# A change to a kernel

A Trainium2 kernel in Tile for eight cores. Each change is traced through the code before it is run; then its result is given, and at the end why.

## The inputs

From the reference program:

~~~python
D_MODEL = 1024
BATCH = 1
SEQ = 512
DEPTH = 2
HEAD_DIM = 64
CONV_CH = D_MODEL // 4
CONV_WIDTH = 31
ATT_WIDTH = 3 * D_MODEL // 8
N_ATT_HEADS = ATT_WIDTH // HEAD_DIM
DILATION_PAIRS = ((128, 1), (512, 4), (2048, 16))
ATT_BLOCK = 128
ALIBI_MAX_EXP = 8.0
MASK_VALUE = -1e30
REC_WIDTH = 3 * D_MODEL // 8
REC_KEY_DIM = 64
REC_VAL_DIM = 64
N_REC_HEADS = REC_WIDTH // REC_VAL_DIM
REC_KEY_WIDTH = N_REC_HEADS * REC_KEY_DIM
REC_CHUNK = 64
F_TINY = 1e-30
MIX_WIDTH = CONV_CH + ATT_WIDTH + REC_WIDTH
IN_SPLITS = (CONV_CH, CONV_CH, ATT_WIDTH, ATT_WIDTH, ATT_WIDTH,
             REC_KEY_WIDTH, REC_KEY_WIDTH, REC_KEY_WIDTH, REC_WIDTH, REC_WIDTH)
IN_COLS = sum(IN_SPLITS)
D_FF = ((8 * D_MODEL // 3 + 127) // 128) * 128
FFN_CONV_WIDTH = 3
N_MOD = 6
EPS = 1e-6
kernel_name = "hybrid_conv_dilattn_hgrn2_encoder"
_drawn_inputs = setup_float32
def setup_float32(seed: int = 0) -> dict:
    key = jax.random.key(0)
    ks = jax.random.split(key, 18)
    f32 = jnp.float32
    D = D_MODEL
    def nrm(k, shape, scale):
        return jax.random.normal(k, shape, f32) * scale
    return {
        "x": nrm(ks[0], (BATCH, SEQ, D), 1.0),
        "c": nrm(ks[1], (BATCH, D), 1.0),
        "w_ada": nrm(ks[2], (DEPTH, D, N_MOD * D), 0.5 * D ** -0.5),
        "b_ada": nrm(ks[3], (DEPTH, N_MOD * D), 0.02),
        "norm1_w": 1.0 + nrm(ks[4], (DEPTH, D), 0.05),
        "w_in": nrm(ks[5], (DEPTH, D, IN_COLS), D ** -0.5),
        "conv_a_w": nrm(ks[6], (DEPTH, CONV_WIDTH, CONV_CH), CONV_WIDTH ** -0.5),
        "conv_a_b": nrm(ks[7], (DEPTH, CONV_CH), 0.02),
        "ln_a_w": 1.0 + nrm(ks[8], (DEPTH, CONV_CH), 0.05),
        "ln_a_b": nrm(ks[9], (DEPTH, CONV_CH), 0.02),
        "lb_gamma": nrm(ks[10], (DEPTH, 2, REC_KEY_WIDTH), 1.0),
        "rec_norm_w": 1.0 + nrm(ks[11], (DEPTH, REC_WIDTH), 0.05),
        "w_out": nrm(ks[12], (DEPTH, MIX_WIDTH, D), MIX_WIDTH ** -0.5),
        "norm2_w": 1.0 + nrm(ks[13], (DEPTH, D), 0.05),
        "w_up": nrm(ks[14], (DEPTH, D, 2 * D_FF), D ** -0.5),
        "conv_f_w": nrm(ks[15], (DEPTH, FFN_CONV_WIDTH, 2 * D_FF), FFN_CONV_WIDTH ** -0.5),
        "w_down": nrm(ks[16], (DEPTH, D_FF, D), D_FF ** -0.5),
        "final_norm_w": 1.0 + nrm(ks[17], (D,), 0.05),
    }
def setup_float32(seed=0):
    import zlib
    import numpy as np
    out = dict(_drawn_inputs(seed))
    spreads = {}
    factors = {'norm1_w': 3.777,
     'conv_a_b': 8.0,
     'ln_a_w': 21.875,
     'ln_a_b': 49.546,
     'lb_gamma': 4.865,
     'rec_norm_w': 6.388,
     'norm2_w': 8.0}
    for name, (base, spread) in spreads.items():
        noise = np.random.default_rng([zlib.crc32(name.encode()), seed]).standard_normal(out[name].shape)
        drawn = base * np.exp(spread * noise) if base else spread * noise
        out[name] = __import__('jax').numpy.asarray(drawn.astype(out[name].dtype))
    for name, factor in factors.items():
        out[name] = (out[name] * factor).astype(out[name].dtype)
    return out
def setup_inputs():
    return {k: jnp.asarray(v).astype(jnp.bfloat16) for k, v in setup_float32(0).items()}
~~~

## The kernel

This version passes the check below. Parts that the changes do not touch are left out, as marked.

~~~python
import contextlib
import numpy as np
import ml_dtypes
import concourse.bass as bass
from concourse import mybir
F32 = mybir.dt.float32
BF = mybir.dt.bfloat16
A = mybir.ActivationFunctionType
O = mybir.AluOpType
AX = mybir.AxisListType
GROUPS = [list(range(8))]
LEVELS = (1, 2, 4, 8, 16, 32, 64)
MASKED = LEVELS[:-1]
EPS = 1e-6
VECS = ("convp.E", "qa.A")
MODS = ("psT.E", "Sv0.D")
YS = ((0, 3), (3, 5), (5, 7), (7, 8))
LNEXP = "natural_log_exp_and_others"
ORDER = (
    "hs.D Gms.P Phi.A oFms.D Plo.A kklo.A Pta.D projC.E sqs.A Pts.D kkhi.A Gc.P qn.D ka.A kkm.D qnc.P qq1.D qq2.D "
    "convp.E Q0.D Kh1.P qa.A Pn0.D knc.P gsg.A Q1.D G1.D gc.A Pn1.D psQ0.E Kh2.P Q2.D cvsg.A pss0.E TAB.A psQ1.E "
    "L0.D G2.P projV.E Am01.D Kh3.P Pn2.D Pe0.A Am00.D G3.P Q3.D av.D Kh4.P Pn3.D pss2.E taps.E L1.D VI.A G4.P "
# ... lines 23 to 30 left out
def input_shard_spec():
    sh = ("core_a", "core_b", "hbm")
    return {"c": (None, sh), "w_ada": (None, sh, None)}
def _consts():
    c = np.zeros((128, 128 * 3 + 64 * len(MASKED)), np.float32)
    c[:, 0:128] = np.eye(128)
    c[:, 128:256] = np.eye(128)[::-1]
    c[0:64, 256:320] = 1.0 / 64
    c[64:128, 320:384] = 1.0 / 64
    s = np.arange(128)[:, None]
    t = np.arange(64)[None, :]
    for i, h in enumerate(MASKED):
        c[:, 384 + 64 * i : 448 + 64 * i] = (s // (2 * h) == t // h) & (s % (2 * h) < h)
    return c.astype(ml_dtypes.bfloat16)
def _alibi():
    p = np.arange(128)[:, None]
    j = np.arange(896)[None, :]
    d = np.abs(p - j + 384)
    cnt = (d <= 64).astype(np.int64) + ((d % 4 == 0) & (d <= 256)) + ((d % 16 == 0) & (d <= 1024))
    out = np.zeros((8, 128, 896), np.float32)
    for c in range(8):
        h = c % 6
        slope = np.float32(2.0 ** (-8.0 * (h + 1) / 6))
        out[c] = np.where(cnt > 0, slope * d - np.log(np.maximum(cnt, 1)), 1e30)
    return out
class Core:
# ... lines 57 to 68 left out
    def t(self, name, dt=BF, p=128, tag=None, cols=512):
        return self.sb.tile([p, cols], dt, name=name, tag=tag or name)
    def eng(self, e):
        return {"D": self.nc.vector, "P": self.nc.gpsimd}[e]
    def copy(self, e, out, in_, **kw):
        if e == "A":
            self.k.act(out, in_, A.Copy, **kw)
        else:
            self.eng(e).tensor_copy(out, in_)
    def bank(self, dt, name, tag="bank"):
        return self.k.bank(dt, name, tag)
    @staticmethod
    def rev(ap):
        return ap[:, ::-1]
    def osl(self, u0):
        half = u0 // 256
        return slice(64 * half, 64 * half + 64), u0 - 256 * half
    def warm(self, n):
        for _ in range(n):
            self.k.mm(self.oF[:, 256:384], self.k.ident, self.k.cst[:, 0:128], False, False)
    def projV(self, e):
        self.psVI = self.bank(F32, "psVI", "att")
        for a in range(4):
            for k in range(8):
                self.k.mm(self.psVI[:, 128 * a : 128 * a + 128], self.k.hpA[:, k, 16 + 128 * a : 144 + 128 * a],
                          self.k.W[:, k, 6:8, :].rearrange("p a b -> p (a b)"), a == 0 and k == 0, k == 7)
    def projC(self, e):
        self.psC = self.bank(F32, "psC", "att")
        for k in range(8):
            self.k.mm(self.psC[:], self.k.W[:, k, 2:4, :].rearrange("p a b -> p (a b)"), self.k.hpA[:, k, 16:528], k == 0, k == 7)
    def Plo(self, e):
        self.k.act(self.P_[self.lo, :], self.psA[self.lo, :], A.Sigmoid)
    def Phi(self, e):
        self.k.act(self.P_[self.hi, :], self.rev(self.psA[self.hi, :]), A.Sigmoid)
    def kkhi(self, e):
        self.k.act(self.kk[self.hi, :], self.rev(self.psA[self.hi, :]), A.Sigmoid, scale=-1.0)
    def kklo(self, e):
        self.k.act(self.kk[self.lo, :], self.psA[self.lo, :], A.Sigmoid, scale=-1.0)
    def sqs(self, e):
        self.sq = self.sb.tile([128, 512], F32, name="sqr", tag="L", bufs=3)
        self.k.act(self.sq[self.hi, :], self.psD[self.hi, :], A.Sigmoid)
    def gsg(self, e):
        self.gsg_ = self.t("gsg")
        self.k.act(self.gsg_[self.hi, :], self.psC[self.hi, :], A.Sigmoid)
    def gc(self, e):
        self.gc_ = self.t("gc")
        self.k.act(self.gc_[self.hi, :], self.psC[self.hi, :], A.Copy, scale=self.k.V2[self.hi, 12 + self.l : 13 + self.l])
    def TAB(self, e):
        self.k.table(LNEXP)
    def Pta(self, e):
        if self.l == 1:
            if e == "A":
                self.k.act(self.P_[:], self.P_[:], A.Identity, scale=self.k.oml[:], bias=self.k.lb[:])
            else:
                self.nc.vector.tensor_scalar(self.P_[:], self.P_[:], self.k.oml[:], self.k.lb[:], O.mult, O.add)
    def Pts(self, e):
        self.nc.vector.tensor_scalar(self.P_[:], self.P_[:], 1e-30, None, O.max)
    def kkm(self, e):
        if self.l == 1:
            self.nc.vector.tensor_scalar(self.kk[:], self.kk[:], self.k.oml[:], None, O.mult)
    def knbm(self, e):
        self.copy(e, self.knb_[self.hi, :], self.rev(self.kk[self.hi, :]))
    def Gms(self, e):
        self.nc.gpsimd.memset(self.G_[:], 1.0)
    def Gc(self, e):
        v = lambda t: t[:].rearrange("p (b two) -> p b two", two=2)
        self.nc.gpsimd.tensor_copy(v(self.G_)[:, :, 0], v(self.P_)[:, :, 1])
    def qn(self, e):
        self.nc.vector.tensor_tensor(self.qn_[self.hi, :], self.sq[self.hi, :], self.psD[self.hi, :], O.mult)
    def qq(self, e, which):
        if which == 1:
            self.nc.vector.tensor_copy(self.qq_[self.lo, :], self.qn_[self.hi, :])
        else:
            self.nc.vector.tensor_copy(self.qq_[self.hi, :], self.rev(self.qn_[self.hi, :]))
    def qnc(self, e):
        self.copy(e, self.qn_[self.lo, :], self.qn_[self.hi, :])
    def knc(self, e):
        self.copy(e, self.knb_[self.lo, :], self.kk[self.lo, :])
    def ka(self, e):
        self.ka_ = self.t("ka", p=64)
        self.copy(e, self.ka_[:], self.psD[self.lo, :])
    def qa(self, e):
        self.qa_ = self.t("qa", p=64)
        self.copy(e, self.qa_[:], self.psC[self.lo, :], scale=-0.125)
    def VI(self, e):
        self.VI_ = self.sb.tile([128, 4, 128], BF, name="VI", tag="VI")
        self.copy(e, self.VI_[:].rearrange("p a c -> p (a c)"), self.psVI[:])
    def psR(self, e):
        self.psR_ = self.bank(F32, "psR")
        for a in range(4):
            self.k.mm(self.psR_[:, 64 * a : 64 * a + 64], self.k.J, self.VI_[:, 3 - a, 64:128], True, True)
    def Vr(self, e):
        self.Vr_ = self.sb.tile([128, 4, 64], BF, name="Vr", tag="Vr")
        self.copy(e, self.Vr_[:].rearrange("p a c -> p (a c)"), self.psR_[:, 0:256])
    def V(self, d):
        return self.VI_[:, :, 64:128] if d == 0 else self.Vr_[:]
    def hs(self, e):
        self.hs_ = self.sb.tile([128, 8, 94], BF, name="hs", tag="hs")
        self.nc.vector.tensor_copy(self.hs_[:], self.k.hpA[:, :, bass.ds(1 + 64 * self.k.pid, 94)])
    def convp(self, e):
        self.psconv = self.bank(F32, "psconv")
        for m in (2, 3, 0, 1):
            for k in range(8):
                self.k.mm(self.psconv[:, 96 * m : 96 * m + 94], self.k.Wc[:, k, 128 * m : 128 * m + 128], self.hs_[:, k, :], k == 0, k == 7)
    def cvsg(self, e):
        self.cvsg_ = self.sb.tile([128, 2, 94], F32, name="cvsg", tag="cvsg")
        v = self.psconv[:, 0:384].rearrange("p (m t) -> p m t", t=96)
        self.k.act(self.cvsg_[:], v[:, 2:4, 0:94], A.Sigmoid)
    def av(self, e):
        self.av_ = self.sb.tile([128, 2, 94], BF, name="av", tag="av")
        v = self.psconv[:, 0:384].rearrange("p (m t) -> p m t", t=96)
        self.nc.vector.tensor_tensor(self.av_[:], v[:, 0:2, 0:94], self.cvsg_[:], O.mult)
    def taps(self, e):
        self.pstap = self.bank(F32, "pstap")
        for h in range(2):
            for t in range(31):
                self.k.mm(self.pstap[:, 64 * h : 64 * h + 64], self.k.diag[:, h, t, :], self.av_[:, h, t : t + 64], t == 0, t == 30)
    def cvy(self, e):
        self.y = self.sb.tile([128, 2, 64], F32, name="cvy", tag="cvy")
        for h in range(2):
            self.k.act(self.y[:, h, :], self.pstap[:, 64 * h : 64 * h + 64], A.Identity, bias=self.k.V2[:, 2 * self.l + h : 1 + 2 * self.l + h])
    def pm(self, e, which):
        if which == 1:
            self.pmt = self.bank(F32, "pm")
        src = self.y if which == 1 else self.y2
        for h in range(2):
            self.k.mm(self.pmt[:, 64 * (which - 1) : 64 * which], self.k.ones256[:], src[:, h, :], h == 0, h == 1)
    def cvc(self, e):
        self.yc = self.sb.tile([128, 2, 64], F32, name="cvc", tag="cvc")
        self.nc.vector.tensor_tensor(self.yc[:], self.y[:], self.pmt[:, 0:64].unsqueeze(1).to_broadcast([128, 2, 64]), O.subtract)
    def cv(self, e, which):
        self.y2 = self.sb.tile([128, 2, 64], F32, name="cv2", tag="cv2")
        self.k.act(self.y2[:], self.yc[:], A.Square)
    def cvr(self, e):
        self.cvr_ = self.sb.tile([128, 64], F32, name="cvr", tag="cvr")
        self.k.act(self.cvr_[:], self.pmt[:, 64:128], A.Ln, bias=self.k.eps[:])
        self.k.act(self.cvr_[:], self.cvr_[:], A.Exp, scale=-0.5)
    def cvd(self, e):
        self.nc.vector.tensor_tensor(self.yc[:], self.yc[:], self.cvr_[:].unsqueeze(1).to_broadcast([128, 2, 64]), O.mult)
    def cvaff(self, e):
        for h in range(2):
            w, b = (self.k.V2[:, c + 2 * self.l + h : c + 1 + 2 * self.l + h] for c in (4, 8))
            if e == "A":
                self.k.act(self.yc[:, h, :], self.yc[:, h, :], A.Identity, scale=w, bias=b)
            else:
                self.nc.vector.tensor_scalar(self.yc[:, h, :], self.yc[:, h, :], w, b, O.mult, O.add)
    def cvmax(self, e):
        self.e_ = self.sb.tile([128, 2, 64], F32, name="cve", tag="cve")
        self.nc.vector.tensor_scalar(self.e_[:], self.yc[:], -40.0, None, O.max)
    def cve(self, e):
        self.k.act(self.e_[:], self.e_[:], A.Exp, scale=-1.0)
        self.k.act(self.e_[:], self.e_[:], A.Ln, bias=1.0)
        self.k.act(self.e_[:], self.e_[:], A.Exp, scale=-1.0)
    def aT(self, e):
        self.aT_ = self.sb.tile([128, 2, 64], BF, name="aT", tag="aT")
        self.nc.vector.tensor_tensor(self.aT_[:], self.yc[:], self.e_[:], O.mult)
    def psQ(self, e, q):
        self.psQt[q] = self.bank(F32, "psQ", "att")
        self.k.mm(self.psQt[q][:], self.qa_[:, 128 * q : 128 * q + 128], self.ka_[:], True, True)
    def L(self, e, q):
        L = self.Lt[q] = self.sb.tile([128, 512], F32, name="L", tag="L", bufs=3)
        mx = self.mx[q] = self.sb.tile([128, 3], F32, name="mx", tag="mx", bufs=4)
        off = 384 - 128 * q
        self.nc.vector.tensor_tensor_reduce(out=L[:], in0=self.psQt[q][:], in1=self.k.alibi[:, off : off + 512], scale=1.0, scalar=3e38,
                                            op0=O.add, op1=O.min, accum_out=mx[:, 0:1])
    def Pe(self, e, q):
        self.Pt[q] = self.sb.tile([128, 512], BF, name="Pe", tag="Pe", bufs=2)
        self.k.act(self.Pt[q][:], self.Lt[q][:], A.Exp, scale=-1.0, bias=self.mx[q][:, 0:1], accum_out=self.mx[q][:, 1:2])
    def dg(self, e, q):
        self.dgt[q] = self.sb.tile([128, 128], BF, name="dg", tag="dg", bufs=2)
        mx = self.mx[q]
        self.nc.vector.reciprocal(mx[:, 2:3], mx[:, 1:2])
        self.nc.vector.tensor_scalar(self.dgt[q][:], self.k.ident, mx[:, 2:3], None, O.mult)
    def psP(self, e, q):
        self.psPt[q] = self.bank(F32, "psP", "att")
        for b in range(4):
            self.k.mm(self.psPt[q][:, 128 * b : 128 * b + 128], self.Pt[q][:, 128 * b : 128 * b + 128], self.dgt[q][:], True, True)
    def PT(self, e, q):
        self.PTt[q] = self.sb.tile([128, 512], BF, name="PT", tag="PT", bufs=2)
        self.copy(e, self.PTt[q][:], self.psPt[q][:])
    def psO(self, e, q):
        if self.psOt is None:
            self.psOt = self.bank(F32, "psO", "att")
        for b in range(4):
            self.k.mm(self.psOt[0:64, 128 * q : 128 * q + 128], self.VI_[:, b, 0:64], self.PTt[q][:, 128 * b : 128 * b + 128], b == 0, b == 3)
    def mixA(self, e):
        self.mixt()
        self.copy(e, self.mixT[self.lo, :], self.psOt[self.lo, :])
    def mixt(self):
        if not hasattr(self, "mixT"):
            self.mixT = self.t("mixT")
    def oFms(self, e):
        self.oF = self.bank(F32, "oF", "oF")
        self.nc.vector.memset(self.oF[:, 0:384], 0.0)
    def psd(self, e):
        self.psdt = self.bank(F32, "psd")
        for a in range(4):
            c = slice(128 * a, 128 * a + 128)
            self.k.mm(self.psdt[:, c], self.knb_[:, c], self.qn_[:, c], True, True)
    def Ad(self, e):
        self.Adt = self.t("Ad")
        v = lambda t: t[:].rearrange("p (a t) -> p a t", a=4)
        self.nc.vector.tensor_tensor(v(self.Adt), v(self.psdt), self.k.dmask.unsqueeze(1).to_broadcast([128, 4, 128]), O.mult)
    def Ado(self, e):
        for a in range(4):
            ps_, c0 = self.osl(128 * a)
            self.k.mm(self.oF[ps_, c0 : c0 + 128], self.V(0)[:, a, :], self.Adt[:, 128 * a : 128 * a + 128], False, False)
    def half(self, t, i, which):
        return t[:].rearrange("p (b two h) -> p b two h", two=2, h=LEVELS[i])[:, :, which, :]
    def Q(self, e, i):
        Q = self.Qt[i] = self.sb.tile([128, 256], BF, name="Q", tag="Q", bufs=7)
        self.eng(e).tensor_tensor(Q[:].rearrange("p (b h) -> p b h", h=LEVELS[i]), self.half(self.qq_, i, 1), self.half(self.P_, i, 1), O.mult)
    def Kh(self, e, i):
        self.eng(e).tensor_tensor(self.half(self.k.Kh[LEVELS[i]], i, 0), self.half(self.kk, i, 0), self.half(self.G_, i, 0), O.mult)
    def G(self, e, i):
        h = LEVELS[i]
        g = self.half(self.G_, i, 0)
        self.eng(e).tensor_tensor(g, g, self.half(self.P_, i, 1)[:, :, h - 1 : h].to_broadcast([128, 256 // h, h]), O.mult)
    def Pn(self, e, i):
        h = LEVELS[i]
        p = self.half(self.P_, i, 1)
        self.eng(e).tensor_tensor(p, p, self.half(self.P_, i, 0)[:, :, h - 1 : h].to_broadcast([128, 256 // h, h]), O.mult)
    def pss(self, e, i):
        Kh, Q = (self.kk if i == 0 else self.k.Kh[LEVELS[i]]), self.Qt[i]
        for d in range(2):
            self.psst[i, d] = self.bank(F32, "pss")
        for a in range(4):
            for d, rows in enumerate(self.rows):
                self.k.mm(self.psst[i, d][:, 64 * a : 64 * a + 64], Kh[rows, 128 * a : 128 * a + 128], Q[rows, 64 * a : 64 * a + 64], True, True)
    def Am(self, e, i, d):
        Am = self.A_[i, d] = self.sb.tile([128, 4, 64], BF, name="Am", tag="Am", bufs=6)
        sc = self.psst[i, d][:, 0:256].rearrange("p (x t) -> p x t", x=4)
        if LEVELS[i] == LEVELS[-1]:
            self.copy(e, Am[:], sc)
        else:
            self.nc.vector.tensor_tensor(Am[:], sc, self.k.lmask[i].unsqueeze(1).to_broadcast([128, 4, 64]), O.mult)
    def PV(self, e, i, d):
        h = LEVELS[i]
        for a in range(4):
            ps_, c0 = self.osl(128 * (a if d == 0 else 3 - a))
            oap = self.oF[ps_, c0 : c0 + 128].rearrange("p (b two h) -> p b two h", two=2, h=h)[:, :, 1 - d, :]
            rhs = self.A_[i, d][:, a, :]
            self.k.mm(oap, self.V(d)[:, a, :], rhs if d == 0 else self.rev(rhs), False, False)
    def KE(self, e):
        self.KEt = self.t("KE", cols=384)
        self.eng(e).tensor_tensor(self.KEt[:], self.kk[:, 0:384], self.G_[:, 0:384], O.mult)
    def psT(self, e):
        self.psTt = self.bank(BF, "psT")
        for a in range(3):
            self.nc.tensor.transpose(self.psTt[:, 128 * a : 128 * a + 128], self.KEt[:, 128 * a : 128 * a + 128], self.k.ident)
    def KT(self, e):
        self.KTt = self.t("KT", cols=384)
        self.copy(e, self.KTt[:], self.psTt[:, 0:384])
    def psS(self, e):
        self.psSt = self.bank(F32, "psS")
        for a in range(3):
            for d, rows in enumerate(self.rows):
                self.k.mm(self.psSt[rows, 64 * a : 64 * a + 64], self.KTt[:, 128 * a + 64 * d : 128 * a + 64 * d + 64], self.V(d)[:, a, :], True, True)
        self.Svt = self.sb.tile([128, 3, 64], F32, name="Sv", tag="Sv")
        self.Sbt = self.sb.tile([128, 3, 64], BF, name="Sb", tag="Sb")
    def Sv(self, e, a):
        u = self.psSt[:, 64 * a : 64 * a + 64]
        if a == 0:
            self.nc.vector.tensor_copy(self.Svt[:, 0, :], u)
        else:
            self.nc.vector.scalar_tensor_tensor(self.Svt[:, a, :], self.Svt[:, a - 1, :], self.P_[:, 128 * a + 127 : 128 * a + 128], u, O.mult, O.add)
    def Sb(self, e, a):
        self.copy(e, self.Sbt[:, a, :], self.Svt[:, a, :])
    def Qz(self, e, d):
        r = self.rows[d]
        self.eng(e).tensor_tensor(self.k.Qz[d][r, 128:512], self.qq_[r, 128:512], self.P_[r, 128:512], O.mult)
    def st(self, e, a):
        c = a + 1
        for d in range(2):
            ps_, c0 = self.osl(128 * (c if d == 0 else 3 - c))
            rhs = self.k.Qz[d][:, 128 * c : 128 * c + 128]
            self.k.mm(self.oF[ps_, c0 : c0 + 128], self.Sbt[:, a, :], rhs if d == 0 else self.rev(rhs), False, False)
    def gg(self, e):
        self.ggt = self.t("gg", cols=256)
        for i, rows in enumerate(self.rows):
            c = slice(256 * i, 256 * i + 256)
            self.eng(e).tensor_tensor(self.ggt[rows, :], self.gc_[self.hi, c], self.gsg_[self.hi, c], O.mult)
    def o(self, e, which):
        self.o2t = self.t("o2", cols=256)
        self.k.act(self.o2t[:], self.oF[:, 0:256], A.Square)
    def psN(self, e):
        self.psNt = self.bank(F32, "psN")
        self.psn_mm = self.k.mm(self.psNt[:, 0:256], self.k.ones64, self.o2t[:], True, True)
    def og(self, e):
        self.ogt = self.t("og", tag="ogb", cols=256)
        self.nc.vector.tensor_tensor(self.ogt[:], self.oF[:, 0:256], self.ggt[:], O.mult)
    def rr(self, e):
        self.rrt = self.t("rr", F32, cols=256)
        self.k.act(self.rrt[:], self.psNt[:, 0:256], A.Ln, bias=self.k.eps[:])
    def rb(self, e):
        self.rbt = self.t("rb", tag="rb", cols=256)
        self.k.act(self.rbt[:], self.rrt[:], A.Exp, scale=-0.5)
    def mix(self, e):
        self.mixt()
        for i, rows in enumerate(self.rows):
            self.nc.vector.tensor_tensor(self.mixT[self.hi, 256 * i : 256 * i + 256], self.ogt[rows, :], self.rbt[rows, :], O.mult)
class K:
    def __init__(self, tc, ins, outs):
        self.tc, self.nc, self.ins, self.out = tc, tc.nc, ins, outs[0]
        self.wl = []
        self.table_now = None
        self.table_users = []
    def nosync(self, later, earlier):
        self.tc.add_manual_dep(
            later.ins, earlier.ins.name,
            mybir.DependencyInfo(mybir.DependencyClass.NoSync, mybir.DependencyReason.DATA), reason="order")
    def table(self, which):
        t = self.nc.scalar.preload_act_table_set(which) if isinstance(which, str) else self.nc.scalar.preload_act_table(which)
        for u in self.table_users:
            self.nosync(t, u)
        if self.table_now is not None and not self.table_users:
            self.nosync(t, self.table_now)
        self.table_now, self.table_users = t, []
    def act(self, out, in_, func, **kw):
        a = self.nc.scalar.activation(out, in_, func, **kw)
        if func in (A.Ln, A.Exp, A.Sigmoid, A.Gelu):
            self.nosync(a, self.table_now)
            self.table_users.append(a)
        return a
    def wload(self, out, in_, depth=4, after=None):
        d = self.nc.sync.dma_start(out=out, in_=in_)
        if after is not None:
            self.tc.add_manual_dep(
                d.ins, after.ins.name,
                mybir.DependencyInfo(mybir.DependencyClass.Sync, mybir.DependencyReason.DATA), reason="gate")
        if self.wl:
            self.nosync(d, self.wl[-1])
        if len(self.wl) >= depth:
            self.tc.add_manual_dep(
                d.ins, self.wl[-depth].ins.name,
                mybir.DependencyInfo(mybir.DependencyClass.Sync, mybir.DependencyReason.DATA), reason="pace")
        self.wl.append(d)
        return d
    def mm(self, out, lhsT, rhs, start, stop, **kw):
        return self.nc.tensor.matmul(out, lhsT, rhs, start=start, stop=stop, skip_group_check=True, **kw)
    def bank(self, dt=F32, name="bank", tag="bank"):
        return self.pp.tile([128, 512 if dt == F32 else 1024], dt, name=name, tag=tag, bufs={"bank": 4, "att": 3, "oF": 1}[tag])
    def warm(self, ps, n, after, cols=512):
        for _ in range(n):
            m = self.mm(ps[:, 0:cols], self.ident, self.cst[:, 0:cols], True, True)
            self.nosync(m, after)
        return m
    def ag(self, outs, ins, pattern):
        tc = self.tc
        with tc.collective(replica_groups=GROUPS, shared_outs=outs, sems=len(outs)) as cc:
            for o, i, s in zip(outs, ins, cc.sems):
                cc.remote_dma_broadcast_einops(o, i, remote_sem=s, repeat=pattern)
            for o, s in zip(outs, cc.sems):
                cc.wait_inc(s, 16, acquire=[o])
    def run(self):
        tc, nc = self.tc, self.nc
        with tc.sbuf_pool(name="sb", bufs=1) as sb, tc.psum_pool(name="ps", bufs=1) as pp:
            self.sb, self.pp = sb, pp
            self.body()
    def body(self):
        self.startup()
        for l in range(2):
            self.mixer(l)
            self.ffn(l)
        self.final()
    def startup(self):
        tc, nc, sb, ins = self.tc, self.nc, self.sb, self.ins
        pid = nc.partition_id()
        self.pid = pid
        self.head = pid % 6
        self.table(LNEXP)
        c_sb = sb.tile([128, 1], BF, name="c_sb")
        nc.sync.dma_start(out=c_sb[:], in_=ins["c"].rearrange("o p -> p o"))
        v3 = sb.tile([124, 128], BF, name="v3")
        nc.scalar.dma_start(out=v3[:], in_=ins["conv_a_w"].rearrange("l t (h p) -> (l t h) p", p=128))
        cst = sb.tile([128, 128 * 3 + 64 * len(MASKED)], BF, name="cst")
        cdram = nc.inline_tensor(_consts(), name="cst_tab")
        nc.scalar.dma_start(out=cst[:], in_=cdram[:])
        self.wada = sb.tile([128, 6144], BF, name="wada")
        self.wload(self.wada[:, 0:1024], ins["w_ada"][0, :, 0:1024], 6)
        self.wload(self.wada[:, 1024:2048], ins["w_ada"][0, :, 1024:2048], 6)
        v1 = sb.tile([128, 128], BF, name="v1")
# ... lines 451 to 457 left out
        xs = sb.tile([128, 4, 1024], BF, name="xs", tag="WU")
# ... lines 459 to 461 left out
        v2 = sb.tile([16, 128], BF, name="v2")
# ... lines 463 to 470 left out
        xo = sb.tile([64, 1024], BF, name="xo", tag="K32b")
        self.wload(xo[:], ins["x"][0, bass.ds(64 * pid, 64), :])
        v4 = sb.tile([22, 352], BF, name="v4")
        wf = ins["conv_f_w"].rearrange("l t c -> (l t) c")
        nc.sync.dma_start(out=v4[0:6, :], in_=wf[:, bass.ds(352 * pid, 352)])
        self.alibi = sb.tile([128, 896], F32, name="alibi")
# ... lines 477 to 486 left out
        self.eps = sb.tile([128, 1], F32, name="eps")
        nc.vector.memset(self.eps[:], EPS)
        self.onesk = sb.tile([128, 128], BF, name="onesk")
        nc.vector.memset(self.onesk[:], 1.0 / 1024)
        self.ones256 = sb.tile([128, 128], F32, name="ones256")
        nc.vector.memset(self.ones256[:], 1.0 / 256)
        self.hpA = sb.tile([128, 8, 544], BF, name="hpA")
        nc.gpsimd.memset(self.hpA[:, :, 0:16], 0.0)
        nc.gpsimd.memset(self.hpA[:, :, 528:544], 0.0)
        self.Qz = [sb.tile([128, 512], BF, name=f"Qz{d}") for d in range(2)]
        nc.gpsimd.memset(self.Qz[0][64:128, :], 0.0)
        nc.gpsimd.memset(self.Qz[1][0:64, :], 0.0)
        self.Kh = {}
        for h in LEVELS[1:]:
            self.Kh[h] = sb.tile([128, 512], BF, name=f"Kh{h}")
            nc.gpsimd.memset(self.Kh[h][:], 0.0)
        sg = sb.tile([128, 1], F32, name="csg")
        nc.vector.tensor_scalar(sg[:], c_sb[:], -80.0, None, O.max)
        self.act(sg[:], sg[:], A.Exp, scale=-1.0)
        nc.vector.tensor_scalar(sg[:], sg[:], 1.0, None, O.add)
        nc.vector.reciprocal(sg[:], sg[:])
        cond = sb.tile([128, 1], BF, name="cond")
        nc.vector.tensor_tensor(cond[:], sg[:], c_sb[:], O.mult)
        self.cond = cond
        self.mods = [sb.tile([128, 48], F32, name=f"mod{l}") for l in range(2)]
        vt3 = self.bank(BF, "vt3", "bank")
        nc.tensor.transpose(vt3[:, 0:124], v3[:], self.ident[0:124, 0:124])
        self.V3 = sb.tile([128, 124], BF, name="V3")
        nc.vector.tensor_copy(self.V3[:], vt3[:, 0:124])
        self.build_diag(0)
        self.V1 = sb.tile([128, 128], F32, name="V1")
        part = self.mod_copy(self.mod_mms(0, 0, 16), 0, 0, 16)
        mall = sb.tile([128, 8, 16], F32, name="mall0a")
# ... lines 520 to 527 left out
        ssq = sb.tile([128, 4], F32, name="ssq")
        lnv = sb.tile([128, 4], F32, name="lnv")
        rst = sb.tile([128, 4], F32, name="rst")
        xn = sb.tile([128, 4, 1024], BF, name="xn", tag="WO")
        xts = [self.bank(BF, f"xt{i}", "bank" if i % 2 else "att") for i in range(4)]
        for a in range(4):
            c = slice(a, a + 1)
            junk = sb.tile([128, 1024], BF, name="junk", tag="L", bufs=3)
            if a == 3:
                s2 = sb.tile([128, 1], F32, name="ssq2")
                self.act(junk[:, 0:512], xs[:, a, 0:512], A.Square, accum_out=ssq[:, c])
                nc.vector.tensor_tensor_reduce(out=junk[:, 512:1024], in0=xs[:, a, 512:1024], in1=xs[:, a, 512:1024], scale=1.0, scalar=0.0,
                                               op0=O.mult, op1=O.add, accum_out=s2[:])
                nc.vector.tensor_tensor(ssq[:, c], ssq[:, c], s2[:], O.add)
            elif a != 1:
                self.act(junk[:], xs[:, a, :], A.Square, accum_out=ssq[:, c])
            else:
                nc.vector.tensor_tensor_reduce(out=junk[:], in0=xs[:, a, :], in1=xs[:, a, :], scale=1.0, scalar=0.0,
                                               op0=O.mult, op1=O.add, accum_out=ssq[:, c])
            self.act(lnv[:, c], ssq[:, c], A.Ln, scale=1.0 / 1024, bias=self.eps[:])
            self.act(rst[:, c], lnv[:, c], A.Exp, scale=-0.5)
            x = nc.vector.tensor_scalar(xn[:, a, :], xs[:, a, :], rst[:, c], None, O.mult)
            if a == 1:
# ... lines 551 to 553 left out
            for k in range(8):
                nc.tensor.transpose(xts[k // 2][:, 512 * (k % 2) + 128 * a : 512 * (k % 2) + 128 * a + 128],
                                    xn[:, a, 128 * k : 128 * k + 128], self.ident)
        self.table(A.Sigmoid)
        self.mod_add(0, 0, 16)
        s1, b1 = self.scale_shift(0, 0)
        for k in (0, 2, 1, 3, 4, 6, 5, 7):
            src = xts[k // 2][:, 512 * (k % 2) : 512 * (k % 2) + 512]
            dst = self.hpA[:, k, 16:528]
            if k not in (2, 3, 5):
                nc.vector.tensor_scalar(dst, src, s1[:, k : k + 1], b1[:, k : k + 1], O.mult, O.add)
            else:
                self.act(dst, src, A.Identity, scale=s1[:, k : k + 1], bias=b1[:, k : k + 1])
        self.late_vectors = (xo, v2, v4)
    def vectors(self, stage):
        nc, sb = self.nc, self.sb
        if stage == 0:
            self.vt2 = self.bank(BF, "vt2", "att")
            nc.tensor.transpose(self.vt2[:, 0:16], self.late_vectors[1][:], self.ident[0:16, 0:16])
        else:
            self.V2 = sb.tile([128, 16], F32, name="V2")
            nc.vector.tensor_copy(self.V2[:], self.vt2[:, 0:16])
    def bounds(self):
        gd = self.sb.tile([128, 1], F32, name="gd")
        self.nc.vector.tensor_tensor(gd[:], self.V4[:, 0, 21:22], self.V4[:, 0, 20:21], O.subtract)
        self.lb = self.sb.tile([128, 1], F32, name="lb")
        self.oml = self.sb.tile([128, 1], F32, name="oml")
        self.act(self.lb[:], gd[:], A.Sigmoid)
        self.act(self.oml[:], gd[:], A.Sigmoid, scale=-1.0)
    def own_residual(self, after, summed):
        nc, sb = self.nc, self.sb
# ... lines 585 to 593 left out
        self.xT = sb.tile([128, 8, 64], F32, name="xT")
        x = nc.vector.tensor_copy(self.xT[:].rearrange("p k t -> p (k t)"), xot[:, 0:512])
        self.nosync(x, summed)
        self.V4 = sb.tile([128, 3, 22], F32, name="V4")
# ... lines 598 to 601 left out
    def build_diag(self, l, after=None):
        nc, sb = self.nc, self.sb
        self.diag = sb.tile([128, 2, 31, 128], BF, name="diag", tag="diag")
        w = self.V3[:, 62 * l : 62 * l + 62].rearrange("p (t h) -> p h t", h=2)
        for h in range(2):
            for t0 in range(0, 31, 8):
                n = min(8, 31 - t0)
                d = nc.gpsimd.affine_select(out=self.diag[:, h, t0 : t0 + n, :], in_=w[:, h, t0 : t0 + n].unsqueeze(2).to_broadcast([128, n, 128]),
                                            pattern=[[0, n], [-1, 128]], compare_op=O.is_equal, fill=0.0, base=0, channel_multiplier=1)
                if after is not None:
                    self.nosync(d, after)
    def load_win(self, l, after=None):
        ins, sb = self.ins, self.sb
        w = ins["w_in"][l].rearrange("(k p) c -> p k c", p=128)
        self.W = sb.tile([128, 8, 8, 64], BF, name="W", tag="W")
        for slot, j in enumerate((4, 5, 0, 7, 1, 3, 2, 6)):
            self.wload(self.W[:, :, slot, :], w[:, :, bass.ds(512 + 384 * j + 64 * self.head, 64)], 6 if l == 0 else 4,
                       after=after if slot == 0 else None)
    def load_conv(self, l, after=None, depth=4, between=(None,) * 4):
        ins, sb = self.ins, self.sb
        w = ins["w_in"][l].rearrange("(k p) c -> p k c", p=128)
        self.Wc = sb.tile([128, 8, 512], BF, name="Wc", tag="Wc")
        for q in range(4):
            self.wload(self.Wc[:, 2 * q : 2 * q + 2, :], w[:, 2 * q : 2 * q + 2, 0:512], depth, after=after if q == 0 else None)
            if between[q]:
                between[q]()
    def load_wout(self, l, after=None):
        ins, sb = self.ins, self.sb
        self.WO = sb.tile([128, 6, 1024], BF, name="WO", tag="WO")
        self.WOa = sb.tile([128, 2, 1024], BF, name="WOa", tag="WOa")
        for part in range(2):
            src = ins["w_out"][l, 256 + 384 * part : 640 + 384 * part, :].rearrange("(r p) c -> p r c", p=64)
            for q in range(3):
                self.wload(self.WO[64 * part : 64 * part + 64, 2 * q : 2 * q + 2, :], src[:, 2 * q : 2 * q + 2, :], after=after if part == 0 and q == 0 else None)
        for q in range(2):
            self.wload(self.WOa[:, q, :], ins["w_out"][l, 128 * q : 128 * q + 128, :])
    def load_up(self, l):
        ins, sb = self.ins, self.sb
        self.WU = sb.tile([128, 8, 2, 352], BF, name="WU", tag="WU")
        w = ins["w_up"][l].rearrange("(k p) c -> p k c", p=128)
        for q in range(4):
            for g in range(2):
                self.wload(self.WU[:, 2 * q : 2 * q + 2, g, :], w[:, 2 * q : 2 * q + 2, bass.ds(2816 * g + 352 * self.pid, 352)])
    def load_down(self, l, i, rs=range(8), after=None):
        ins, sb = self.ins, self.sb
        if i == 0 and rs[0] == 0:
            self.WD = sb.tile([128, 8, 3, 1024], BF, name="WD", tag="WD")
        n = (128, 128, 96)[i]
        for r in rs:
            r0 = 352 * r + 128 * i
            self.wload(self.WD[0:n, r, i, :], ins["w_down"][l, r0 : r0 + n, :], after=after if r == rs[0] else None)
    def mod_mms(self, l, g0, g1, after=None, ps=None):
        nc, sb = self.nc, self.sb
        c = g0 if ps is not None else 0
        ps = self.bank(F32, "modps") if ps is None else ps
        for i in range(c, c + g1 - g0):
            g = g0 + i - c
            self.mod_mm = self.mm(ps[:, i : i + 1], self.wada[:, 128 * g : 128 * g + 128], self.cond[:], True, True)
            if after is not None:
                self.nosync(self.mod_mm, after)
        return ps
    def mod_copy(self, ps, l, g0, g1):
        n = g1 - g0
        part = self.sb.tile([128, n], F32, name=f"mpart{l}_{g0}")
        self.nc.vector.tensor_copy(part[:], ps[:, 0:n])
        return part
    def mod_reduce(self, allp, l, g0, g1):
        return self.nc.vector.tensor_reduce(self.mods[l][:, g0:g1], allp[:].rearrange("p r g -> p g r"), AX.X, O.add)
    def mod_add(self, l, g0, g1):
        m = self.mods[l]
        return self.nc.vector.tensor_tensor(m[:, g0:g1], m[:, g0:g1], self.V1[:, 48 * l + g0 : 48 * l + g1], O.add)
    def mod_sum(self, allp, l, g0, g1):
        self.mod_reduce(allp, l, g0, g1)
        return self.mod_add(l, g0, g1)
    def scale_shift(self, l, which):
        nc, sb = self.nc, self.sb
        m = self.mods[l]
        base = 24 * which
        s = sb.tile([128, 8], F32, name=f"sc{l}{which}")
        nw = self.V1[:, 96 + 16 * which + 8 * l : 104 + 16 * which + 8 * l]
        nc.vector.scalar_tensor_tensor(s[:], m[:, base + 8 : base + 16], 1.0, nw, O.add, O.mult)
        return s, m[:, base : base + 8]
    def rstd_own(self, l, fill=None):
        nc, sb = self.nc, self.sb
        sq = sb.tile([128, 8, 64], BF, name="sq", tag="Q32")
        ms = self.bank(F32, "ms")
        for k0, k1 in YS:
            self.act(sq[:, k0:k1, :], self.xT[:, k0:k1, :], A.Square)
            if fill and k0 < 7:
                fill(k0 // 2)
            for k in range(k0, k1):
                m = self.mm(ms[:, 0:64], self.onesk[:], sq[:, k, :], k == 0, k == 7)
                if fill:
                    self.nosync(m, self.mod_mm)
                self.last_ms = m
        r = sb.tile([128, 64], F32, name="rstd", tag="rstd")
        self.act(r[:], ms[:, 0:64], A.Ln, bias=self.eps[:])
        self.act(r[:], r[:], A.Exp, scale=-0.5)
        return r
    def norm_gather(self, l, which, fill=None):
        nc, sb = self.nc, self.sb
        s, b = self.scale_shift(l, which)
        r = self.rstd_own(l, fill)
        xs = sb.tile([128, 8, 64], F32, name="xsr", tag="G")
        for g in range(2):
            ks = slice(4 * g, 4 * g + 4)
            x = nc.vector.tensor_tensor(xs[:, ks, :], self.xT[:, ks, :], s[:, ks].unsqueeze(2).to_broadcast([128, 4, 64]), O.mult)
            self.nosync(x, self.last_res)
        hown = sb.tile([128, 8, 64], BF, name="hown", tag="Ad")
        prev = None
        for g in range(4):
            ks = slice(2 * g, 2 * g + 2)
            x = nc.vector.tensor_tensor(xs[:, ks, :], xs[:, ks, :], r[:].unsqueeze(1).to_broadcast([128, 2, 64]), O.mult)
            if prev is not None:
                self.nosync(x, prev)
            prev = x
            bb = b[:, ks].unsqueeze(2).to_broadcast([128, 2, 64])
            last = (nc.gpsimd if g in (1, 3) else nc.vector).tensor_tensor(hown[:, ks, :], xs[:, ks, :], bb, O.add)
            if g in (0, 2):
                prev = last
        self.last_pool = last
        dst = self.hpA[:, :, 16:528]
        outs = [dst[:, 2 * g : 2 * g + 2, :].rearrange("p k (r f) -> p k r f", r=8) for g in range(4)]
        self.ag(outs, [hown[:, 2 * g : 2 * g + 2, :] for g in range(4)], "R p k f -> S p k R f")
        return self.last_ms
    def residual(self, ys, gate):
        nc, sb = self.nc, self.sb
        for (k0, k1), y in zip(YS, ys):
            for k in range(k0, k1):
                x = self.xT[:, k, :]
                self.last_res = nc.vector.scalar_tensor_tensor(x, y[:, 64 * (k - k0) : 64 * (k - k0) + 64], gate[:, k : k + 1], x, O.mult, O.add)
    def mixer(self, l):
        tc, nc, sb, pp = self.tc, self.nc, self.sb, self.pp
        hp = self.hpA
        H = lambda k: hp[:, k, 16:528]
        psA, psD = (self.bank(F32, n) for n in ("psA", "psD"))
        W = self.W
        if l == 1:
            self.warm(psA, 10, self.last_ms)
        groups = ((psA, 0), (psD, 4))
        if l == 0:
            order = [(groups["AD".index(g)], (int(k),)) for g, k in zip("AAAAAAAADDDDDDDD", "0214365702143657")]
        else:
            order = [(groups["AD".index(g)], range(2 * q, 2 * q + 2)) for g, q in zip("ADAAADDD", (0, 0, 1, 2, 3, 1, 2, 3))]
        for (ps, sl), ks in order:
            for k in ks:
                last = self.mm(ps[:], W[:, k, sl : sl + 2, :].rearrange("p a b -> p (a b)"), H(k), k == 0, k == 7)
                if l == 1 and k == 3 and sl == 0:
                    self.load_conv(1, last)
                    self.load_wout(1)
                    self.load_up(1)
                    self.load_down(1, 0)
        if l == 0:
            self.load_wout(0)
            self.load_up(0)
        if l == 1:
            self.bounds()
        rx = sb.tile([128, 8, 64], BF, name="rx", tag="rx")
        core = Core(self, l, psA, psD)
        E = mybir.EngineType
        with tc.manual_schedule(engines={E.PE, E.DVE, E.Activation, E.Pool}):
            for tok in ORDER:
                name, eng = tok.split(".")
                if name.startswith("warm"):
                    core.warm(int(name[4:]))
                    continue
                if l == 0 and tok in VECS:
                    self.vectors(VECS.index(tok))
                if l == 0 and tok == MODS[0]:
                    mps = self.mod_mms(0, 16, 48)
                if l == 0 and tok == MODS[1]:
                    part = self.mod_copy(mps, 0, 16, 48)
                    mod = sb.tile([128, 8, 32], F32, name="mall0b")
                    block = contextlib.ExitStack()
                    cc = block.enter_context(tc.collective(replica_groups=GROUPS, shared_outs=[mod[:], rx[:]], sems=2))
                    cc.remote_dma_broadcast_einops(mod[:], part[:], remote_sem=cc.sems[1], repeat="R p f -> S p R f")
                f = getattr(core, name.rstrip("0123456789"))
                f(eng, *[int(ch) for ch in name[len(name.rstrip("0123456789")) :]])
        if l == 0:
            for q in range(6):
                self.wload(self.wada[:, 1024 * q : 1024 * q + 1024], self.ins["w_ada"][1, :, 1024 * q : 1024 * q + 1024])
        mixT, self.aT, self.psn_mm = core.mixT, core.aT_, core.psn_mm
        if l == 1:
            block = contextlib.ExitStack()
            cc = block.enter_context(tc.collective(replica_groups=GROUPS, shared_outs=[rx[:]], sems=1))
        cc.remote_dma_broadcast_einops(rx[:], mixT[:].rearrange("p (s f) -> p s f", s=8), remote_sem=cc.sems[0], rearrange="R p S f -> S p R f")
        if l == 0:
            cc.wait_inc(cc.sems[1], 16, acquire=[mod[:]])
        cc.wait_inc(cc.sems[0], 16, acquire=[rx[:]])
        block.close()
        ys = [self.bank(F32, f"y{i}") for i in range(4)]
        for (k0, k1), y in zip(YS, ys):
            for m in range(k0, k1):
                for h in range(2):
                    last = self.mm(y[:, 64 * (m - k0) : 64 * (m - k0) + 64], self.WOa[:, h, 128 * m : 128 * m + 128], self.aT[:, h, :], m == k0 and h == 0, False)
        if l == 0:
            summed = self.mod_sum(mod, 0, 16, 48)
            held = self.own_residual(last, summed)
            self.load_down(0, 0, range(6), held)
        self.warm(self.bank(F32, "wm", "att"), 3, last)
        for (k0, k1), y in zip(YS, ys):
            for m in range(k0, k1):
                for r in range(6):
                    self.last_y = self.mm(y[:, 64 * (m - k0) : 64 * (m - k0) + 64], self.WO[:, r, 128 * m : 128 * m + 128], rx[:, r, :], False, r == 5)
        self.residual(ys, self.mods[l][:, 16:24])
    def ffn(self, l):
        tc, nc, sb = self.tc, self.nc, self.sb
        fill = None
        if l == 0:
            self.last_ms = self.last_y
            mps = self.bank(F32, "modps")
            fill = lambda q: self.mod_mms(1, 12 * q, 12 * q + 12, self.last_ms, mps)
        self.norm_gather(l, 1, fill)
        if l == 0:
            self.mod_mms(1, 36, 48, self.last_ms, mps)
            part = self.mod_copy(mps, 1, 0, 48)
        self.table(A.Gelu)
        if l == 0:
            self.build_diag(1, self.last_pool)
        W, hp = self.WU, self.hpA
        TN = (128, 128, 96)
        def up(i, g, ks, c0, c1, ps):
            for k in ks:
                m = self.mm(ps[0 : TN[i], 0 : c1 - c0], W[:, k, g, 128 * i : 128 * i + TN[i]], hp[:, k, 16 + c0 : 16 + c1], k == 0, k == 7)
            return m
        def conv(i, g, c0, c1, p0, ps, u):
            n = TN[i]
            w = lambda t: self.V4[0:n, i, 6 * g + 3 * l + t : 6 * g + 3 * l + t + 1]
            a = self.act(u[0:n, :], ps[0:n, c0 - p0 : c1 - p0], A.Copy, scale=w(1))
            if i == 2 and c0 + g == 0:
                self.nosync(a, self.gelu)
            a0, b1 = max(c0, 1), min(c1, 511)
            t = nc.vector.scalar_tensor_tensor(u[0:n, a0 - c0 :], ps[0:n, a0 - 1 - p0 : c1 - 1 - p0], w(0), u[0:n, a0 - c0 :], O.mult, O.add)
            t2 = nc.vector.scalar_tensor_tensor(u[0:n, 0 : b1 - c0], ps[0:n, c0 + 1 - p0 : b1 + 1 - p0], w(2), u[0:n, 0 : b1 - c0], O.mult, O.add)
            if i == 2:
                self.nosync(t, self.tap)
                self.nosync(t2, self.tap)
            else:
                self.tap = t2
        def gate_mult(i, c0, c1, ac, ug, uv):
            n = TN[i]
            gl = sb.tile([128, c1 - c0], BF, name="gl", tag="Pe", bufs=2)
            self.gelu = self.act(gl[0:n, :], ug[0:n, :], A.Gelu)
            (nc.gpsimd if i < 2 else nc.vector).tensor_tensor(ac[0:n, c0:c1], gl[0:n, :], uv[0:n, :], O.mult)
        rxs = [sb.tile([128, 8, 64], BF, name=f"rf{i}", tag=("kk", "qq", "qn")[i]) for i in range(3)]
        outs = [rx[0:n] for rx, n in zip(rxs, TN)]
        if l == 0:
            mall = sb.tile([128, 8, 48], F32, name="mall1")
            outs.append(mall[:])
        block = contextlib.ExitStack()
        cc = block.enter_context(tc.collective(replica_groups=GROUPS, shared_outs=outs, sems=len(outs)))
        for i in range(3):
            ac = sb.tile([128, 512], BF, name="ac", tag="PT", bufs=2)
            if i < 2:
                pss = [self.bank(F32, "psu", ("bank", "att")[g]) for g in range(2)]
                if i == 0:
                    self.warm(pss[1], 7, self.last_ms if l else self.mod_mm)
                for q in range(4) if i == 0 else (None,):
                    for g in (1, 0):
                        last = up(i, g, range(8) if q is None else range(2 * q, 2 * q + 2), 0, 512, pss[g])
                        if q == 0 and g == 1:
                            hold = last
                if i == 0:
                    if l == 0:
                        self.load_down(0, 0, range(6, 8), hold)
                        hold = None
                    self.load_down(l, 1, range(8), hold)
                    self.load_down(l, 2)
                us = [None, None]
                for g in (1, 0):
                    us[g] = sb.tile([128, 512], F32, name="u", tag="L", bufs=3)
                    conv(i, g, 0, 512, 0, pss[g], us[g])
                gate_mult(i, 0, 512, ac, us[0], us[1])
            else:
                halves = ((0, 320, 0, 321), (320, 512, 319, 512))
                pss = {}
                for h, (c0, c1, p0, p1) in enumerate(halves):
                    for g in (1, 0):
                        pss[h, g] = self.bank(F32, "psu", ("bank", "att")[g])
                        last = up(i, g, range(8), p0, p1, pss[h, g])
                for h, (c0, c1, p0, p1) in enumerate(halves):
                    us = [sb.tile([128, c1 - c0], F32, name="uh", tag=f"uh{h}{g}") for g in range(2)]
                    for g in (1, 0):
                        conv(i, g, c0, c1, p0, pss[h, g], us[g])
                    gate_mult(i, c0, c1, ac, us[0], us[1])
            if i == 2:
                cc.wait_inc(cc.sems[0], 16, acquire=[outs[0]])
            cc.remote_dma_broadcast_einops(outs[i], ac[0 : TN[i], :].rearrange("p (s f) -> p s f", s=8), remote_sem=cc.sems[i],
                                           rearrange="R p S f -> S p R f")
            if l == 0 and i == 0:
                cc.remote_dma_broadcast_einops(mall[:], part[:], remote_sem=cc.sems[3], repeat="R p f -> S p R f")
        self.table(LNEXP)
        ys = [self.bank(F32, f"yd{i}", ("oF", "bank", "bank", "att")[i]) for i in range(4)]
        def down(i):
            n = TN[i]
            for (k0, k1), y in zip(YS, ys):
                for m in range(k0, k1):
                    for r in range(8):
                        d = self.mm(y[:, 64 * (m - k0) : 64 * (m - k0) + 64], self.WD[0:n, r, i, 128 * m : 128 * m + 128], rxs[i][0:n, r, :],
                                    i == 0 and r == 0 and m == k0, i == 2 and r == 7)
                        if m == 0 and r == 0:
                            first = d
            return first, d
        down(0)
        for o, sem in list(zip(outs, cc.sems))[1:]:
            cc.wait_inc(sem, 16, acquire=[o])
        block.close()
        first, _ = down(1)
        if l == 0:
            self.load_win(1, first)
        down(2)
        if l == 0:
            self.mod_sum(mall, 1, 0, 48)
        self.residual(ys, self.mods[l][:, 40:48])
        if l == 0:
            self.norm_gather(1, 0)
            self.table(A.Sigmoid)
    def final(self):
        tc, nc, sb = self.tc, self.nc, self.sb
        ms = self.bank(F32, "ms")
        xw = sb.tile([128, 8, 64], BF, name="xw", tag="Ad")
        sq = sb.tile([128, 8, 64], BF, name="sq", tag="Q32")
        pts = [self.bank(BF, f"pt{g}", "att") for g in range(2)]
        def turn(q):
            for k in range(*YS[q]):
                g, c = divmod(k, 4)
                t = nc.tensor.transpose(pts[g][0:64, 128 * c : 128 * c + 128], xw[:, k, :], self.ident)
                self.nosync(t, last)
        for q, (k0, k1) in enumerate(YS):
            ks = slice(k0, k1)
            eng = nc.vector if q == 3 else nc.gpsimd
            x = eng.tensor_tensor(xw[:, ks, :], self.xT[:, ks, :], self.V4[:, 0, 12 + k0 : 12 + k1].unsqueeze(2).to_broadcast([128, k1 - k0, 64]), O.mult)
            if q == 3:
                self.nosync(x, self.last_res)
            self.act(sq[:, ks, :], self.xT[:, ks, :], A.Square)
            for k in range(k0, k1):
                last = self.mm(ms[0:64, 0:1], sq[:, k, :], self.onesk[:, 0:1], k == 0, k == 7)
            if q:
                turn(q - 1)
        turn(3)
        r = sb.tile([64, 1], F32, name="rfin")
        self.act(r[:], ms[0:64, 0:1], A.Ln, bias=self.eps[0:64, :])
        self.act(r[:], r[:], A.Exp, scale=-0.5)
        fo = [sb.tile([64, 512], BF, name=f"fo{g}", tag=("Pe", "PT")[g], bufs=2) for g in range(2)]
        fa = [sb.tile([64, 8, 512], BF, name=f"fa{g}", tag=("W", "Wc")[g]) for g in range(2)]
        nc.vector.tensor_scalar(fo[0][:], pts[0][0:64, 0:512], r[:], None, O.mult)
        self.act(fo[1][:], pts[1][0:64, 0:512], A.Copy, scale=r[:])
        self.ag([f[:] for f in fa], [f[:] for f in fo], "R p f -> S p R f")
        for g in range(2):
            nc.sync.dma_start(out=self.out[0][:, 512 * g : 512 * g + 512].rearrange("(r p) f -> p r f", p=64), in_=fa[g][:])
def kernel(tc, ins, outs):
    K(tc, ins, outs).run()
~~~

## The check

Each version is built for the chip and then run in the instruction-level simulator with its race detector on. The run must end, and the outputs must be finite and agree with the reference within bounds. A version can fail by a data race, a semaphore race, a deadlock, NaN or inf, wrong values, a read of memory that it has not written, or a refusal by the build. The simulator fills memory that was never written with NaN and refuses most reads of bytes that still belong to an earlier tile. Tile gives a tile its slot at its first write; tiles of one tag take their slots in the order in which the code first writes them, while other ready work may be reordered; a deadlock over slots is found when the kernel is built. The race detector takes semaphore waits and drains, with what follows from them, as order. Queue order serves between TensorE's matmuls and transposes, except in the row-tile case below; on another engine it does not order a compute instruction's write after an earlier compute instruction's read, whatever the distance. It also counts as data races, when nothing orders them, two engines on one PSUM bank and 32-partition quadrant, reads included; two matmuls from different row tiles of one tiling mode into one bank and quadrant; and two Pool instructions in which different Q7 cores both read or both write the same 16 partitions, the cores being counted from each operand's start partition. A wait on an engine's compute instruction covers its earlier compute instructions. Most reads of SBUF or PSUM bytes last written under another tensor's name are refused, padding included.

## Change 1, to the kernel above

~~~diff
--- before.py
+++ after.py
@@ -386,7 +386,7 @@
         self.table_now, self.table_users = t, []
     def act(self, out, in_, func, **kw):
         a = self.nc.scalar.activation(out, in_, func, **kw)
-        if func in (A.Ln, A.Exp, A.Sigmoid, A.Gelu):
+        if func in (A.Ln, A.Exp, A.Sigmoid, A.Gelu, A.Abs_reciprocal_sqrt):
             self.nosync(a, self.table_now)
             self.table_users.append(a)
         return a
@@ -695,8 +695,7 @@
                     self.nosync(m, self.mod_mm)
                 self.last_ms = m
         r = sb.tile([128, 64], F32, name="rstd", tag="rstd")
-        self.act(r[:], ms[:, 0:64], A.Ln, bias=self.eps[:])
-        self.act(r[:], r[:], A.Exp, scale=-0.5)
+        self.act(r[:], ms[:, 0:64], A.Abs_reciprocal_sqrt, bias=self.eps[:])
         return r
     def norm_gather(self, l, which, fill=None):
         nc, sb = self.nc, self.sb
@@ -789,6 +788,7 @@
             cc.wait_inc(cc.sems[1], 16, acquire=[mod[:]])
         cc.wait_inc(cc.sems[0], 16, acquire=[rx[:]])
         block.close()
+        self.table(A.Abs_reciprocal_sqrt)
         ys = [self.bank(F32, f"y{i}") for i in range(4)]
         for (k0, k1), y in zip(YS, ys):
             for m in range(k0, k1):
@@ -890,7 +890,7 @@
                                            rearrange="R p S f -> S p R f")
             if l == 0 and i == 0:
                 cc.remote_dma_broadcast_einops(mall[:], part[:], remote_sem=cc.sems[3], repeat="R p f -> S p R f")
-        self.table(LNEXP)
+        self.table(A.Abs_reciprocal_sqrt)
         ys = [self.bank(F32, f"yd{i}", ("oF", "bank", "bank", "att")[i]) for i in range(4)]
         def down(i):
             n = TN[i]
@@ -940,8 +940,7 @@
                 turn(q - 1)
         turn(3)
         r = sb.tile([64, 1], F32, name="rfin")
-        self.act(r[:], ms[0:64, 0:1], A.Ln, bias=self.eps[0:64, :])
-        self.act(r[:], r[:], A.Exp, scale=-0.5)
+        self.act(r[:], ms[0:64, 0:1], A.Abs_reciprocal_sqrt, bias=self.eps[0:64, :])
         fo = [sb.tile([64, 512], BF, name=f"fo{g}", tag=("Pe", "PT")[g], bufs=2) for g in range(2)]
         fa = [sb.tile([64, 8, 512], BF, name=f"fa{g}", tag=("W", "Wc")[g]) for g in range(2)]
         nc.vector.tensor_scalar(fo[0][:], pts[0][0:64, 0:512], r[:], None, O.mult)
~~~

### Trace

1. Hunks in order.
   - `act`: `A.Abs_reciprocal_sqrt` joins the functions tied to `self.table_now` and recorded in `table_users`.
   - `rstd_own`: Ln then Exp(-0.5) on `r` (F32 [128,64], tag "rstd") becomes one activation reading `ms[:, 0:64]`.
   - `mixer`: a new table load after `block.close()`.
   - `ffn`: the load before `yd` banks changes its set.
   - `final`: the Ln/Exp pair on `r` [64,1] becomes one activation.
   - No tag, semaphore, bank or shape changes.

2. Is the arithmetic the same? The old pair gives exp(-0.5·ln(ms+eps)) = (ms+eps)^-0.5. The new call gives 1/sqrt(|1·ms+eps|). `onesk` holds 1/1024 and `sq` holds squares, so ms is at least 0 and the argument is at least about 1e-6. The absolute value changes nothing and no division by zero arises. With ms near 1 the result is near 1.

3. Are the operands legal? In `rstd_own` the input is an F32 PSUM bank, the output is F32 SBUF, and the bias is `self.eps[:]`, [128,1]. In `final` these are `ms[0:64, 0:1]`, `r[:]` [64,1] and `self.eps[0:64, :]`. The partition counts match. `eps` is written by `nc.vector.memset(self.eps[:], EPS)` in startup. ScalarE may read PSUM and write SBUF.

4. Does the builder accept the function, and is it accurate? The Trainium skill (ScalarE: Activation LUTs) names known accuracy issues for `Rsqrt` and `Reciprocal`, and says nothing on this member. That leaves a risk of refusal or of loose values. The results feed bf16 writes (`hown`, `fo`), so a table error of a few hundred ulp of fp32 would vanish there.

5. Which set is active at each use? Startup loads LNEXP; its Exp, Ln, Exp users precede `self.table(A.Sigmoid)`. In mixer(0) the Sigmoid users `Phi`, `Plo`, `kklo`, `kkhi`, `sqs`, `gsg`, `cvsg` come before `TAB`, which loads LNEXP. `Pe0` to `Pe3`, `cvr`, `cve`, `rr`, `rb` become its users. The new load then takes a NoSync edge after every one of these through `for u in self.table_users`. Could it slide before `rb`? No, since `rb` calls `self.k.act` with A.Exp and is in the list.

6. Next, ffn(0) calls `norm_gather(0, 1, fill)`, whose activation gets `nosync(a, self.table_now)`, an edge after the new load, and enters `table_users`. `self.table(A.Gelu)` then follows it. Without the first hunk the Gelu load could overtake the activation; with it the order is fixed.

7. In ffn the Gelu users, one each for i=0 and i=1 and two for i=2, precede the second new load. For l=0, `norm_gather(1, 0)` uses it and `self.table(A.Sigmoid)` follows that user. Mixer(1) and `bounds` use Sigmoid, then `TAB`, then the new load, then ffn(1)'s norm, Gelu, the load again, and `final`. Does any Exp or Ln remain under the new set? None in the printed lines; part of `own_residual` is left out, and nothing is claimed for it.

8. Are the untracked functions safe? Among others, Square runs in `rstd_own` and `final`, Copy in `conv` and `fo[1]`, Identity in `cvy`. The skill's table-set section says cheap functions appear in every set, listing relu, copy, identity and abs; Square is not in that list by name. It also says a back-end pass loads a table before any activation needing one. A missing Square would therefore cost a load rather than values.

9. Do the removed instructions take an order with them? The Exp rewrote `r` in place after the Ln. Now one instruction writes `r`, and VectorE reads it through `r[:].unsqueeze(1)`; Tile tracks that RAW edge and the WAR edge on the single "rstd" slot from one norm to the next. In `final`, VectorE and ScalarE read `r` as scales after the same write. The ScalarE read of `ms` still waits for the last matmul, k==7, so there is no bank conflict. `last_ms` is unchanged.

10. Could a load create a cycle? Its edges go only to earlier ScalarE instructions, and the later activation points back at it. The mixer load sits after `manual_schedule` has exited and after `block.close()`, outside the collective. The ffn load keeps its old place inside the block. All edges run from later to earlier in trace order, so no cycle forms, and no slot is taken.

11. Weighing: the only open points are acceptance and accuracy of the function, and neither is shown to fail. The riskiest access is the activation in `rstd_own` between the loads, closed by `self.nosync(a, self.table_now)` together with the extended tuple in `act`. The forecast is that the kernel passes.

Verdict before the run: it passes the check (chance of passing: 86 in 100).

### Result

The version passed the check.

## Why change 1 passed

A near version was refused by the build:

~~~text
AssertionError: tensor_scalar on nc.gpsimd: op0=add and op1=pow must each be one of bypass, add, subtract, mult, max, min, is_equal, is_gt, is_ge, is_le, is_lt, the Pool engine's TENSOR_SCALAR op set (neuron-cc: NCC_IXCG966 "Instruction engine check failed (Pool)"; a bit-vector op pair is a Vector-engine-only form there, NCC_IBIR766). not_equal and the bit-vector ops run on nc.vector.tensor_scalar; divide, pow, mod and abs_max on neither engine's tensor_scalar
~~~

From that version to this one:

~~~diff
--- before.py
+++ after.py
@@ -387,5 +387,5 @@
     def act(self, out, in_, func, **kw):
         a = self.nc.scalar.activation(out, in_, func, **kw)
-        if func in (A.Ln, A.Exp, A.Sigmoid, A.Gelu):
+        if func in (A.Ln, A.Exp, A.Sigmoid, A.Gelu, A.Abs_reciprocal_sqrt):
             self.nosync(a, self.table_now)
             self.table_users.append(a)
@@ -696,5 +696,5 @@
                 self.last_ms = m
         r = sb.tile([128, 64], F32, name="rstd", tag="rstd")
-        nc.gpsimd.tensor_scalar(r[:], ms[:, 0:64], EPS, -0.5, O.add, O.pow)
+        self.act(r[:], ms[:, 0:64], A.Abs_reciprocal_sqrt, bias=self.eps[:])
         return r
     def norm_gather(self, l, which, fill=None):
@@ -789,4 +789,5 @@
         cc.wait_inc(cc.sems[0], 16, acquire=[rx[:]])
         block.close()
+        self.table(A.Abs_reciprocal_sqrt)
         ys = [self.bank(F32, f"y{i}") for i in range(4)]
         for (k0, k1), y in zip(YS, ys):
@@ -890,5 +891,5 @@
             if l == 0 and i == 0:
                 cc.remote_dma_broadcast_einops(mall[:], part[:], remote_sem=cc.sems[3], repeat="R p f -> S p R f")
-        self.table(LNEXP)
+        self.table(A.Abs_reciprocal_sqrt)
         ys = [self.bank(F32, f"yd{i}", ("oF", "bank", "bank", "att")[i]) for i in range(4)]
         def down(i):
@@ -940,5 +941,5 @@
         turn(3)
         r = sb.tile([64, 1], F32, name="rfin")
-        nc.gpsimd.tensor_scalar(r[:], ms[0:64, 0:1], EPS, -0.5, O.add, O.pow)
+        self.act(r[:], ms[0:64, 0:1], A.Abs_reciprocal_sqrt, bias=self.eps[0:64, :])
         fo = [sb.tile([64, 512], BF, name=f"fo{g}", tag=("Pe", "PT")[g], bufs=2) for g in range(2)]
         fa = [sb.tile([64, 8, 512], BF, name=f"fa{g}", tag=("W", "Wc")[g]) for g in range(2)]
~~~

Done as one instruction that reads `ms` directly, the reciprocal square root needs an engine that can both evaluate it and read a PSUM bank. Here `self.act(r[:], ms[:, 0:64], A.Abs_reciprocal_sqrt, bias=self.eps[:])` runs on ScalarE, which may read PSUM. The line in `final` does the same with `self.eps[0:64, :]`. Since `ms` is a mean of squares and `EPS` is added, the argument is positive and the absolute value changes nothing.

The near version wrote `nc.gpsimd.tensor_scalar(..., O.add, O.pow)` at both places. The message gives the deciding rule: Pool's TENSOR_SCALAR takes add but not pow, and pow is on neither engine's `tensor_scalar`, so renaming the engine to Vector would not have helped. The message does not name the line; likely it is the one in `rstd_own`, traced first. The PSUM page adds a second objection that the message does not raise: GpSimd cannot access PSUM, and `ms` is a PSUM bank.

The table state is the other thing to keep in order, though by the back-end pass of step 8 a slip there would cost a load rather than values. `self.table(A.Abs_reciprocal_sqrt)` stands before each use, `self.nosync(a, self.table_now)` keeps the activation behind it, and the extended tuple in `act` makes the following Gelu or Sigmoid load wait behind the activation. No run here removes those lines, so what their absence does is not run.

The trace in hindsight. The forecast was right. Step 3 decided it: legal operands on ScalarE; steps 5 and 6 trace the order of load, activation and next load. The counts hold: Gelu has four users per ffn, one each for i=0 and i=1 and two for i=2. The result settles step 4's doubts for the build and the simulator's values; accuracy on the chip stays open. Step 8 inferred that Square needs no tracking from the back-end pass, since Square is not in the page's filler list. Step 5's order of tokens rests partly on the left-out lines of `ORDER`, and step 7 set part of `own_residual` aside.

To carry over. When a Ln and Exp pair is replaced by one instruction, check that the chosen engine's form of it accepts every ALU op and can read the operand's memory. If it is an activation with its own table, check too that its load, its use and the next load are ordered.
